# A change to a kernel

A Trainium2 kernel in raw Bass. Each change is traced through the code before it is run; then its result is given, and at the end why.

## The inputs

From the reference program:

~~~python
D_MODEL = 1024
BATCH = 1
SEQ = 256
DEPTH = 1
CHUNK = 64
N_HEADS_A = 4
HEAD_DIM_A = 64
WIDTH_A = N_HEADS_A * 2 * HEAD_DIM_A
Q_BLOCK = 128
N_HEADS_B = 8
HEAD_DIM_B = 64
WIDTH_B = N_HEADS_B * HEAD_DIM_B
N_PREV_CHUNKS = 8
REL_CLIP = 128
IN_COLS = 3 * WIDTH_A + 3 * WIDTH_B + 2 * D_MODEL
N_EXPERTS = 32
TOP_K = 4
D_FF = 1024
SWIGLU_ALPHA = 1.702
SWIGLU_LIMIT = 7.0
EXPERT_BLOCK = 128
DEEPNORM_ALPHA = (2 * DEPTH) ** 0.25
DEEPNORM_BETA = (8 * DEPTH) ** -0.25
LN_EPS = 1e-5
DEPTH_2 = 2
CONV_DIM = D_MODEL // 2
CONV_WIDTH = 3
HG_HEADS = 4
HG_DK = 128
HG_DV = (D_MODEL // 2) // HG_HEADS
HG_FDIM = HG_HEADS * HG_DK
HG_WIDTH = HG_HEADS * HG_DV
SB_HEADS = 16
SB_HEAD_DIM = D_MODEL // SB_HEADS
SB_WIDTH = SB_HEADS * SB_HEAD_DIM
D_FF_2 = 4 * D_MODEL
N_EVEN = (DEPTH_2 + 1) // 2
N_ODD = DEPTH_2 // 2
AB_IN = 3 * CONV_DIM + 2 * HG_FDIM + 2 * HG_WIDTH
AB_MIX = CONV_DIM + HG_WIDTH
EPS = 1e-6
_drawn_inputs = setup_inputs
def setup_inputs(seed=0):
    out = dict(first_inputs(seed))
    for name, value in second_inputs(seed + 1).items():
        if name != "x":
            out[name + "_2"] = value
    return out
def setup_inputs(seed=0):
    import zlib
    import numpy as np
    out = dict(_drawn_inputs(seed))
    spreads = {}
    factors = {'b_gate': 8.0,
     'lambda_q1': 24.707,
     'lambda_k1': 3.845,
     'lambda_q2': 4.682,
     'lambda_k2': 6.963,
     'subln_w': 5.234,
     'rel_bias': 8.0,
     'w_branch_b': 2.9,
     'b_router': 8.0,
     'b_exp_in': 8.0,
     'b_exp_out': 8.0,
     'norm_mix_2': 4.687,
     'norm_mlp_2': 23.16,
     'hg_norm_2': 64.0,
     'lb_logits_2': 7.597,
     'q_norm_2': 200.0,
     'k_norm_2': 200.0,
     'w_qkv_2': 8.0,
     'w_out_c_2': 8.0}
    for name, (base, spread) in spreads.items():
        noise = np.random.default_rng([zlib.crc32(name.encode()), seed]).standard_normal(out[name].shape)
        drawn = base * np.exp(spread * noise) if base else spread * noise
        out[name] = __import__('jax').numpy.asarray(drawn.astype(out[name].dtype))
    for name, factor in factors.items():
        out[name] = (out[name] * factor).astype(out[name].dtype)
    return out
~~~

## The kernel

This version passes the check below. Parts that the changes do not touch are left out, as marked.

~~~python
import math
from contextlib import ExitStack
import concourse.bass as bass
import concourse.mybir as mybir
F32 = mybir.dt.float32
F32R = mybir.dt.float32r
I32 = mybir.dt.int32
ALU = mybir.AluOpType
ACT = mybir.ActivationFunctionType
AX = mybir.AxisListType.X
ds = bass.ds
P = 128
D = 1024
S = 256
TT = S // P
KT = D // P
COLS = 512
CK = 4
RING = 4
# ... lines 20 to 31 left out
E = 32
TOPK = 4
CAP = 64
PASSES = S // CAP
class Core:
    def __init__(self, nc, ctx, dram):
        self.nc, self.ctx, self.dram = nc, ctx, dram
# ... lines 39 to 41 left out
    def sb(self, name, shape, dt=F32, ctx=None):
        return (ctx or self.ctx).enter_context(self.nc.sbuf_tensor(name, shape, dt))
    def sem(self, name):
        return self.ctx.enter_context(self.nc.semaphore(name))
# ... lines 46 to 49 left out
        self.used = c.sem(name + "used")
# ... lines 51 to 60 left out
    c.choice = c.sb("choice", [P, TT, 2, CAP], ctx=c.moe)
    c.slot_number = c.sb("slot_number", [P, SLOTS], ctx=c.moe)
# ... lines 63 to 76 left out
    c.items = Items(c)
def make_split(c, name, ctx):
    c.wh = c.sb("wh" + name, [P, RING, CK, COLS], F32R, ctx=ctx)
    c.wl = c.sb("wl" + name, [P, RING, CK, COLS], F32R, ctx=ctx)
def rows_cols(matrix, row, col):
    return matrix[ds(row, CK * P), ds(col, COLS)].rearrange("(k p) n -> p k n", p=P)
def make(nc, ctx, dram):
    c = Core(nc, ctx, dram)
    c.ident = c.sb("ident", [P, P])
    c.raw = c.sb("raw", [P, RING, CK, COLS])
    with ExitStack() as early:
        c.xth = c.sb("xth", [P, KT, S], F32R, ctx=early)
        c.xtl = c.sb("xtl", [P, KT, S], F32R, ctx=early)
# ... lines 90 to 92 left out
    c.mv = c.sb("mv", [P, TT, 2])
    c.rv = c.sb("rv", [P, TT])
    c.rs = c.sb("rs", [P, TT])
    c.spill = c.sb("spill", [1, PASSES * E + 1], I32)
    c.psum = ctx.enter_context(nc.psum_tensor("banks", [P, 8, COLS], F32))
    c.bank = [c.psum[:, b, :] for b in range(8)]
# ... lines 99 to 101 left out
    c.used = c.sem("used")
    c.rv_ready = c.sem("rv_ready")
    c.rs_ready = c.sem("rs_ready")
    c.turned = c.sem("turned")
    c.xh_ready = c.sem("xh_ready")
    c.xl_ready = c.sem("xl_ready")
# ... lines 108 to 121 left out
def load_chunk(c, sp, n, slot, src, whole=False):
# ... lines 123 to 134 left out
def multiply_last(c, pe, n, slot, k0, banks, xh=None, xl=None, long=False):
# ... lines 136 to 146 left out
def multiply_rows(c, pe, n, slot, k0, banks, first, last, xh=None, xl=None, long=False, turn=None):
    xh, xl = xh or c.xth, xl or c.xtl
    pe.wait_ge(c.low_ready, n + 1)
    for k in range(CK):
        if turn is not None and k % 2 == 0:
            pe.wait_ge(c.xl_ready, turn + (k0 + k) // 2 + 1)
        for m in range(len(banks)):
            toks = slice(m * P, m * P + P)
            for j, (x, w) in enumerate(((xh, c.wh), (xh, c.wl), (xl, c.wh))):
                mm = pe.matmul(banks[m][:, :], x[:, k0 + k, toks], w[:, slot, k],
                               start=first and k == 0 and j == 0, stop=last and k == CK - 1 and j == 2,
                               skip_group_check=long)
    mm.then_inc(c.used, 1)
def multiply_tile(c, pe, n, slot, k0, bank, m, first, done):
    pe.wait_ge(c.low_ready, n + 1)
    toks = slice(m * P, m * P + P)
    for k in range(CK):
        for j, (x, w) in enumerate(((c.xth, c.wh), (c.xth, c.wl), (c.xtl, c.wh))):
            mm = pe.matmul(bank[:, :], x[:, k0 + k, toks], w[:, slot, k], start=first and k == 0 and j == 0,
                           stop=k == CK - 1 and j == 2, skip_group_check=True)
    mm.then_inc(done, 1)
def multiply_cols(c, pe, n, slot, k0, banks, first, last, xh=None, xl=None, turn=None):
# ... lines 169 to 181 left out
def linked(c, dve, ins):
    c.chain += 1
    ins.then_inc(c.vec_step, 1)
    dve.wait_ge(c.vec_step, c.chain)
# ... lines 186 to 199 left out
        last = dve.scalar_tensor_tensor(x[:, m], x[:, m], c.mv[:, m, 0:1], gain, ALU.subtract, ALU.mult)
# ... lines 201 to 203 left out
        last = dve.scalar_tensor_tensor(x[:, m], x[:, m], c.rs[:, m:m + 1], shift, ALU.mult, ALU.add)
    linked(c, dve, last)
def turn_pe(c, pe, v, x, banks, kt=KT):
# ... lines 207 to 212 left out
def turn_columns_pe(c, pe, x, at, banks, kt=4):
# ... lines 214 to 219 left out
def turn_act(c, act, v, banks, kt=KT, at=0):
    for b in range(kt // 2):
        act.wait_ge(c.turned, v + b + 1)
        act.activation(c.xth[:, at + 2 * b:at + 2 * b + 2, :], banks[b][:, :].rearrange("p (k s) -> p k s", k=2),
                       ACT.Copy).then_inc(c.xh_ready, 1)
def turn_dve(c, dve, v, banks, kt=KT, at=0):
    for b in range(kt // 2):
        dve.wait_ge(c.xh_ready, v + b + 1)
        part = slice(at + 2 * b, at + 2 * b + 2)
        dve.tensor_tensor(c.xtl[:, part, :], banks[b][:, :].rearrange("p (k s) -> p k s", k=2),
                          c.xth[:, part, :].bitcast(F32), ALU.subtract).then_inc(c.xl_ready, 1)
def turned_all(c, pe, v, kt=KT):
    pe.wait_ge(c.xl_ready, v + kt // 2)
# ... lines 233 to 238 left out
        self.layer, self.first, self.count, self.bank = layer, first, count, bank
        self.chunks = PANEL * count
        self.W = c.chunk
        c.parts += 1
        self.stored = 16 * c.parts
        self.number = c.parts
        self.sums = sums
        self.rows = rows
# ... lines 247 to 254 left out
GROUP = 32
# ... lines 256 to 261 left out
def keep_busy(c, pe, bank, count):
    for _ in range(count):
        pe.matmul(bank[:, 0:P], c.ident[:, :], c.ident[:, :], start=True, stop=True, skip_group_check=True)
# ... lines 265 to 267 left out
        mm = pe.matmul(c.bank[part.bank][k * GROUP:k * GROUP + GROUP, :],
                       c.silu[:, h * CK + k, PANELS - 1 - p:PANELS - 1 - p + GROUP],
                       rows[:, k], start=j == part.given and (k > 0 or part.given == 0),
                       stop=j == part.chunks - 1, skip_group_check=True)
# ... lines 272 to 314 left out
    W = c.chunk
    panels = 10
    after = panels * 2
    w_in = d["w_in"][0]
    c.qka = c.sb("qka", [P, 2, 4, S], ctx=c.mix)
    c.at = c.sb("at", [P, 2, 512], ctx=c.mix)
# ... lines 321 to 340 left out
    normed = c.sem("normed")
# ... lines 342 to 581 left out
def phase_attend(c):
# ... lines 583 to 598 left out
    block = c.block
    with ExitStack() as local:
# ... lines 601 to 603 left out
        at = c.at
# ... lines 605 to 612 left out
        W, after = part.W, part.chunks - GIVEN
# ... lines 614 to 623 left out
        def _(pe):
# ... lines 625 to 644 left out
            def mix(u):
# ... lines 646 to 649 left out
                for j in range(1 if u < diff else 2):
                    for k in range(TT):
# ... lines 652 to 655 left out
                        else:
                            v0 = (2 * h + j) * 64
                            mm = pe.matmul(c.bank[6][:, j * 64:j * 64 + 64], wt, c.vb[:, k, v0:v0 + 64],
# ... lines 659 to 716 left out
        def _(dve):
# ... lines 718 to 763 left out
            for u in range(units + 2):
# ... lines 765 to 768 left out
                if u == units + 1:
                    dve.sem_inc(c.low_ready, after)
# ... lines 771 to 789 left out
    c.pick = c.sb("pick", [P, TT, E], ctx=c.moe)
    c.weight = c.sb("weight", [P, TT, E], ctx=c.moe)
    c.place = c.sb("place", [P, TT, PASSES, E], ctx=c.moe)
    c.place_of = c.place[:, :, :, :].rearrange("p m b e -> p m (b e)")
def phase_merge(c):
    nc, d = c.nc, c.dram
    W = c.chunk
    after = 8
    w_out = d["w_out"][0]
    st, it = c.moe_ring, c.items
    bias_loaded = c.sem("moe_bias_loaded")
    bias_turned = c.sem("moe_bias_turned")
    ln_loaded = c.sem("ln1_loaded")
    merged = c.sem("merged")
    added = c.sem("added")
# ... lines 805 to 814 stand in the diff
    first = c.first_part
    with ExitStack() as local:
# ... lines 817 to 827 stand in the diff
        number = c.sb("number", [P, E], ctx=local)
        lg = c.sb("lg", [P, TT, E], ctx=local)
        top = c.sb("top", [P, TT, 8], ctx=local)
        index = c.sb("index", [P, TT, 8], mybir.dt.uint32, ctx=local)
        indexf = c.sb("indexf", [P, TT, 8], ctx=local)
        gate = c.sb("gate", [P, TT, TOPK], ctx=local)
# ... lines 834 to 839 stand in the diff
            def expert(n):
# ... lines 841 to 854 left out
            for j in range(2):
# ... lines 856 to 862 stand in the diff
            pool.wait_ge(c.folded, 1)
            pool.memset(ones[:, :], 1.0).then_inc(tri_step, 1)
            pool.wait_ge(tri_step, 1)
            pool.affine_select(out=before[:, :], in_=ones[:, :], compare_op=ALU.is_gt, fill=0.0, base=0,
                               pattern=[[1, P]], channel_multiplier=-1).then_inc(tri_step, 1)
# ... lines 868 to 874 stand in the diff
            for n in range(AHEAD, 4):
                split_high(c, act, W + n, (W + n) // RING + 1, n % RING)
            for j, name in enumerate(("ln1_g", "ln1_b")):
                act.dma_start(norm[:, j, :], d[name][0].partition_broadcast(P)).then_inc(ln_loaded, 16)
            act.dma_start(wr[:, :, :], d["w_router"][0].rearrange("(k p) e -> p k e", p=P)).then_inc(ln_loaded, 16)
            act.dma_start(br[:, :], d["b_router"][0].partition_broadcast(P)).then_inc(ln_loaded, 16)
            split_high(c, act, W + 4, (W + 4) // RING + 1, 4 % RING)
# ... lines 882 to 902 stand in the diff
        def _(dve):
# ... lines 904 to 922 left out
            for m in range(TT):
                if m == 0:
                    dve.wait_ge(half_used, 1)
# ... lines 926 to 928 left out
                linked(c, dve, gated(mg[:, m, COLS:D], m, c.bank[6 + m][:, :], slice(COLS, D)))
                dve.tensor_tensor(mg[:, m, COLS:D], mg[:, m, COLS:D], gb[:, m, :], ALU.add).then_inc(merged, 1)
            split_low(c, dve, W + 5, 5 % RING)
# ... lines 932 to 940 stand in the diff
                                                        c.bank[(4, 0)[h] + m][:, :], ALU.mult, ALU.add))
                return dve.bn_stats(c.stats[:, m, h, :], c.x[:, m, cols])
            def stats(m):
# ... lines 944 to 1013 stand in the diff
                                         ALU.is_gt)
# ... lines 1015 to 1021 stand in the diff
            multiply_rows(c, pe, W + 2, 2 % RING, 0, c.bank[0:2], True, True)
            pe.wait_ge(c.mod_kept, 1)
            multiply_tile(c, pe, W + 3, 3 % RING, 0, c.bank[6], 0, True, half_used)
# ... lines 1025 to 1027 left out
            turned_all(c, pe, 8, 4)
            multiply_rows(c, pe, W + 4, 4 % RING, CK, c.bank[4:6], True, False, long=True)
            pe.wait_ge(merged, 4)
# ... lines 1031 to 1076 stand in the diff
FRONT = 2
HALF = 64
FF = 1024
def first_rows(w, k):
# ... lines 1081 to 1086 stand in the diff
            return c.sem("item_" + signal)
        self.chosen = sem("chosen")
        self.gathered = sem("gathered")
        self.low_rows = sem("low_rows")
        self.high_rows = sem("high_rows")
# ... lines 1092 to 1096 left out
        self.turned = sem("turned")
# ... lines 1098 to 1100 left out
        self.y_kept = sem("y_kept")
        self.combined = sem("combined")
# ... lines 1103 to 1114 stand in the diff
                              c.weight[:, m, ds(expert, 1)], ALU.is_equal, ALU.mult)
    x.then_inc(it.weighed, 1)
def gather_pe(c, pe, it, n, par, count):
    pe.wait_ge(it.chosen, n + 1)
    wide = count * CAP
    for g in range(2):
        bank = c.bank[hid_banks(c, par) + g]
        for k in range(CK):
            kk = g * CK + k
            rows = slice(kk // 2 * 2 * P + kk % 2, kk // 2 * 2 * P + kk % 2 + 2 * P - 1, 2)
            for m in range(TT):
                mm = pe.matmul(bank[:, k * wide:k * wide + wide], c.x[:, m, rows],
                               c.choice[:, m, 0:count, :].rearrange("p a s -> p (a s)"),
                               start=m == 0, stop=m == TT - 1)
        mm.then_inc(it.gathered, 1)
def keep_low_act(c, act, it, n, par, count):
    wide = count * CAP
    act.wait_ge(it.gathered, n * 2 + 1)
    act.copy(c.xs[:, 0:CK, 0:wide], c.bank[hid_banks(c, par)][:, 0:CK * wide].rearrange("p (k s) -> p k s", k=CK)
             ).then_inc(it.low_rows, 1)
def keep_high_dve(c, dve, it, n, par, count):
    wide = count * CAP
    dve.wait_ge(it.gathered, n * 2 + 2)
    dve.tensor_copy(c.xs[:, CK:KT, 0:wide],
                    c.bank[hid_banks(c, par) + 1][:, 0:CK * wide].rearrange("p (k s) -> p k s", k=CK)
                    ).then_inc(it.high_rows, 1)
def rows_ready(pe, it, n):
    pe.wait_ge(it.low_rows, n + 1)
    pe.wait_ge(it.high_rows, n + 1)
# ... lines 1144 to 1148 left out
def keep_back_act(c, act, it, seq, par):
    act.wait_ge(it.back_turned, seq + 1)
    act.wait_ge(it.combined, seq + 1)
    act.copy(c.back[:, :], c.bank[hid_banks(c, par) + 1][:, 0:S]).then_inc(it.back_kept, 1)
def first_layer_pe(c, st, pe, k, slot, laps, par, own):
    pe.wait_ge(st.arrived[slot], laps)
    for r in range(2):
        for pn in range(2):
            for half in range(2):
                at = r * 2 * FF + half * FF + pn * COLS
                mm = pe.matmul(c.bank[hid_banks(c, par) + pn][half * HALF:half * HALF + HALF, :],
                               c.xs[:, 2 * k + r, own * CAP:own * CAP + CAP], st.slots[slot][:, at:at + COLS], start=k == 0 and r == 0,
                               stop=k == FIRST - 1 and r == 1, skip_group_check=True)
    mm.then_inc(st.used, 1)
def second_layer_pe(c, st, pe, j, slot, laps, par, halves=None):
    pe.wait_ge(st.arrived[slot], laps)
    for r in range(4):
        if halves is not None and r == 2:
            pe.wait_ge(halves, 16 * (E * ITEM // EXPERT_SLOTS + 1))
        for half in range(2):
            at = r * D + half * COLS
            mm = pe.matmul(c.bank[hid_banks(c, par)][half * HALF:half * HALF + HALF, :], c.acts[:, 4 * j + r, :],
                           st.slots[slot][:, at:at + COLS], start=j == 0 and r == 0, stop=j == SECONDS - 1 and r == 3,
                           skip_group_check=True)
    mm.then_inc(st.used, 1)
def turn_hidden_pe(c, pe, it, seq, par):
    pe.wait_ge(it.gate_kept, seq + 1)
    pe.wait_ge(it.up_kept, seq + 1)
    for q in range(KT):
        pn, at = q // CK, q % CK
        t = pe.transpose(c.bank[hid_banks(c, par) + pn][:, q % CK * P:q % CK * P + P],
                         c.hid[:, pn, at::CK], c.ident[:, :])
    t.then_inc(it.turned, 1)
def combine_pe(c, pe, it, seq, par, tile_done=None):
    pe.wait_ge(it.y_kept, seq + 1)
    pe.wait_ge(it.back_kept, seq + 1)
    for m in range(TT):
        if m and tile_done is not None:
            mm.then_inc(tile_done, 1)
        for half in range(2):
            rows = slice(half * HALF, half * HALF + HALF)
            mm = pe.matmul(c.bank[2 * m + half], c.back[rows, m * P:m * P + P], c.y[rows, :],
# ... lines 1191 to 1203 left out
def keep_y_act(c, st, act, it, seq, par, used):
    act.wait_ge(st.used, used)
    act.wait_ge(it.combined, seq + 1)
    act.copy(c.y[:, :], c.bank[hid_banks(c, par)]).then_inc(it.y_kept, 1)
def swiglu_dve(c, st, dve, it, seq, par, expert, free):
# ... lines 1209 to 1215 left out
    turned = c.psum[:, b0:b0 + 2, :].rearrange("p b (j x) -> p (b j) x", j=CK)
    def bias(at):
        return c.bias_in[:, ds(expert * 16 + at, 8)].unsqueeze(2).to_broadcast([P, 8, CAP])
    dve.wait_ge(it.turned, seq + 2)
# ... lines 1220 to 1233 left out
CYCLE = 10
# ... lines 1235 to 1244 left out
def phase_experts(c):
    nc, d = c.nc, c.dram
    W = c.chunk
    w1, w2 = d["w_exp_in"][0], d["w_exp_out"][0]
    st, it = c.moe_ring, c.items
    moe_loaded = c.sem("moe_loaded")
    weight_turned = c.sem("weight_turned")
    weight_kept = c.sem("weight_kept")
    c.xs = c.sb("xs", [P, KT, 2 * CAP], ctx=c.exp)
# ... lines 1254 to 1268 left out
    def turns(eng, body):
        with eng.Fori(0, E // CYCLE) as i:
            for u in range(CYCLE):
                body(i * CYCLE + u, i, u, True, True)
    ahead, last = E - 2, E - 1
    first_of_last = used(ahead, FIRST - 1)
# ... lines 1275 to 1281 stand in the diff
    c.last_half = st.arrived[(E * ITEM) % EXPERT_SLOTS]
    def load_spill(eng, name):
# ... lines 1284 to 1293 stand in the diff
                        continue
                    sp.wait_ge(st.used, used(seq, j) - EXPERT_SLOTS)
                    e = seq + 1 if layer == 1 else seq
                    w = (w1 if layer == 1 else w2)[ds(e, 1)].rearrange("a r c -> (a r) c")
                    rows = (first_rows if layer == 1 else second_rows)(w, which)
                    if isinstance(seq, int) and seq == last and j == SECONDS - 1:
# ... lines 1300 to 1302 left out
                        sp.dma_start(st.slots[slot(u, j)][:, 2 * D:4 * D], rows[:, 2 * D:4 * D]
                                     ).then_inc(c.last_half, 16)
                    else:
# ... lines 1306 to 1311 stand in the diff
            for u in range(E % CYCLE):
                seq = E // CYCLE * CYCLE + u
# ... lines 1314 to 1327 stand in the diff
                if par and more:
                    keep_low_act(c, act, it, pair(lap, u + 1), 1 - par, 2)
# ... lines 1330 to 1339 left out
            keep_back_act(c, act, it, last, 1)
# ... lines 1341 to 1350 stand in the diff
                if par and more:
                    keep_high_dve(c, dve, it, pair(lap, u + 1), 1 - par, 2)
                swiglu_dve(c, st, dve, it, seq, par, seq, seq * ITEM + (FIRST - ITEM + FRONT + SECONDS))
                if more:
                    dve.wait_ge(it.back_turned, seq + 1)
# ... lines 1356 to 1362 stand in the diff
            dve.wait_ge(it.back_turned, ahead + 1)
# ... lines 1364 to 1366 left out
        @block.tensor
# ... lines 1368 to 1381 stand in the diff
                for h in range(2):
                    pe.matmul(c.bank[2 * m + h], weight_t[:, m * P:m * P + P], bias_out[h],
# ... lines 1384 to 1389 left out
            def turn(seq, lap, u, more, later):
# ... lines 1391 to 1396 left out
                for j, (layer, which) in enumerate(order_of(more)):
# ... lines 1398 to 1401 left out
                    else:
                        if which == 0:
# ... lines 1404 to 1409 stand in the diff
            for k in range(FIRST):
# ... lines 1411 to 1426 left out
def spill_bodies(c):
# ... lines 1428 to 1430 left out
    it = c.items
    def items(eng, name, body):
        count = eng.alloc_register("spill_seq_" + name)
        eng.reg_mov(count, E)
        with eng.If(c.any_spill[name]):
# ... lines 1436 to 1443 left out
            if name == "pe":
                eng.transpose(c.bank[5][:, 0:P], c.ident[:, :], c.ident[:, :]).then_inc(c.moe_summed, 1)
# ... lines 1446 to 1451 left out
            eng.wait_ge(it.combined, E + 1)
# ... lines 1453 to 1459 stand in the diff
        def body(seq, item, e):
# ... lines 1461 to 1466 left out
    def spill_act(act):
# ... lines 1468 to 1473 left out
        items(act, "act", body)
# ... lines 1475 to 1481 stand in the diff
            keep_up_dve(c, st, dve, it, seq, 0, used(seq, FIRST))
            swiglu_dve(c, st, dve, it, seq, 0, e, used(seq, 0))
        items(dve, "dve", body)
    def spill_pe(pe):
        pe.sem_inc(st.used, SPILL_SLOTS)
# ... lines 1487 to 1512 left out
def modulate_act(c, act, v, banks, layer, j, parts=range(KT // 2)):
    shift = mod_cols(c, layer, 3 * j)
    for b in parts:
        act.wait_ge(c.turned, v + b + 1)
# ... lines 1517 to 1519 left out
        h.then_inc(c.xh_ready, 1)
def halve_dve(c, dve, v, parts=range(KT // 2)):
    for b in parts:
        part = slice(2 * b, 2 * b + 2)
        dve.wait_ge(c.xh_ready, v + b + 1)
        linked(c, dve, dve.tensor_copy(c.xth[:, part, :], c.ht[:, part, :]))
        dve.tensor_tensor(c.xtl[:, part, :], c.ht[:, part, :], c.xth[:, part, :].bitcast(F32), ALU.subtract
                          ).then_inc(c.xl_ready, 1)
def turned_half(pe, c, v, h):
    pe.wait_ge(c.xl_ready, v + 2 * h + 2)
FIRST_RMS = 5
def make_second(c):
    c.gate = c.sb("gate_rows", [P, 2, D], ctx=c.two)
    c.diag = c.sb("diag", [P, TT, P], ctx=c.two)
    c.ht = c.sb("ht", [P, KT, S], ctx=c.two)
    c.gain_cols = c.sb("gain_cols", [P, KT], ctx=c.two)
    c.ss = c.sb("ss2", [P, TT], ctx=c.two)
    c.half_ss = c.sb("half_ss", [P, 2, TT], ctx=c.two)
    c.first_ss = c.sb("first_ss", [P, TT], ctx=c.two)
    c.x_ready = c.sem("x_ready")
    c.squared = c.sem("squared")
    c.h_ready = c.sem("h2_ready")
    c.tile_used = c.sem("tile_used")
    c.tiles = 0
# ... lines 1544 to 1555 left out
def root_tile_act(c, act, v, m):
    act.wait_ge(c.rv_ready, v + 1)
    act.activation(c.rs[:, m:m + 1], c.rv[:, m:m + 1], ACT.Sqrt).then_inc(c.rs_ready, 1)
# ... lines 1559 to 1626 left out
    c.kk = [c.sb("kk0", [P, HG, S], ctx=cm), c.sb("kk1", [P, HG, S], ctx=cm)]
# ... lines 1628 to 1686 left out
    W = c.chunk
# ... lines 1688 to 1690 left out
        at = 2 - p % 2 * 2
# ... lines 1692 to 1725 left out
    part.W = c.chunk + 2 * panels
# ... lines 1727 to 1731 left out
    block = c.block
# ... lines 1733 to 1921 left out
    W = c.chunk + PANEL * SCAN_MOD - BEFORE
# ... lines 1923 to 1930 left out
    block = c.block
    with ExitStack() as local:
        qq, kk, key = c.qq, c.kk, c.key
# ... lines 1934 to 2071 left out
        last = dve.tensor_tensor(c.x[:, m, 0:COLS], c.x[:, m, 0:COLS], c.h[:, m, 0:COLS], ALU.add)
# ... lines 2073 to 2120 left out
    W = c.chunk
# ... lines 2122 to 2125 left out
    block = c.block
# ... lines 2127 to 2236 left out
SD = D // SB
def phase_qkv(c):
    nc, d = c.nc, c.dram
    W = c.chunk
# ... lines 2241 to 2245 left out
    normed = c.sem("head_normed")
# ... lines 2247 to 2254 left out
    c.ones = c.sb("ones_sb", [P, S], ctx=cm)
    block = c.block
# ... lines 2257 to 2345 left out
def phase_stick(c):
    nc, d = c.nc, c.dram
    W = c.chunk + PANEL * STICK_MOD
# ... lines 2349 to 2359 left out
    block = c.block
    with ExitStack() as local:
# ... lines 2362 to 2365 left out
        at = c.sb("weights_t", [P, 2, 512], ctx=local)
# ... lines 2367 to 2379 left out
        def _(pe):
# ... lines 2381 to 2398 left out
            def mix(u):
# ... lines 2400 to 2402 left out
                for j in range(2):
                    for k in range(u % 2 + 1):
                        v0 = (u // 2 * 2 + j) * SD
                        mm = pe.matmul(c.bank[6][:, j * SD:j * SD + SD],
# ... lines 2407 to 2533 left out
def program(nc, dram, out):
    with ExitStack() as ctx:
        c = make(nc, ctx, dram)
        c.moe = ExitStack()
# ... lines 2538 to 2556 stand in the diff
                    make_mlp(c)
# ... lines 2558 to 2578 left out
~~~

## The check

Each version is built for the chip and then run in the instruction-level simulator with its race detector on. The run must end, and the outputs must be finite and agree with the reference within bounds. A version can fail by a data race, a semaphore race, a deadlock, NaN or inf, wrong values, a read of memory that it has not written, or a refusal by the build. The simulator fills memory that was never written with NaN and refuses most reads of bytes that still belong to an earlier tile.

## Change 1, to the kernel above

~~~diff
--- before.py
+++ after.py
@@ -805,10 +805,10 @@
     h_ready = c.sem("h_ready")
     logits_done = c.sem("logits_done")
     logits_kept = c.sem("logits_kept")
-    router_split = c.sem("router_split")
     top_step = c.sem("top_step")
-    picked = c.sem("picked")
+    routed = c.routed = c.sem("routed")
     ranked = c.sem("ranked")
+    c.logits_done = logits_done
     tri_step = c.sem("tri_step")
     block = c.block
     half_used = c.sem("half_used")
@@ -817,11 +817,9 @@
         mg = c.o
         gb = c.at
         norm = c.qka[:, :, :, :].rearrange("p j h s -> p j (h s)")
-        bias_rows = c.o[:, 0, 0:CK * P]
+        bias_rows = c.at[:, 0, :]
+        ht = c.o[:, :, :].rearrange("p m (k s) -> p (m k) s", s=S)
         wr = c.sb("wr", [P, KT, E], ctx=local)
-        wrh = c.sb("wrh", [P, KT, E], F32R, ctx=local)
-        wrl = c.sb("wrl", [P, KT, E], F32R, ctx=local)
-        lt = c.sb("logits_t", [E, S], ctx=local)
         br = c.sb("br", [P, E], ctx=local)
         before = c.sb("before", [P, P], ctx=local)
         ones = c.sb("ones", [P, P], ctx=local)
@@ -834,6 +832,7 @@
         gsum = c.sb("gsum", [P, TT], ctx=local)
         hit = c.sb("hit", [P, TT, TOPK, E], ctx=local)
         spillf = c.sb("spillf", [1, PASSES * E + 1], ctx=local)
+        turned_banks = 6, 2
         c.chunk += after
         @block.sync
         def _(sp):
@@ -856,7 +855,6 @@
                 sp.wait_ge(c.used, W + after - RING + 2 * j + 2)
                 expert(3 + 2 * j)
                 expert(4 + 2 * j)
-            sp.wait_ge(logits_done, 1)
             expert(9)
         @block.gpsimd
         def _(pool):
@@ -868,7 +866,7 @@
             pool.wait_ge(tri_step, 2)
             pool.iota(number[:, :], pattern=[[1, E]], base=0, channel_multiplier=0,
                       allow_small_or_imprecise_dtypes=True).then_inc(tri_step, 1)
-            pool.iota(c.slot_number[:, :], pattern=[[0, 2], [1, CAP]], base=0, channel_multiplier=0,
+            pool.iota(c.slot_number[:, :], pattern=[[0, 2], [1, CAP]], base=1, channel_multiplier=0,
                       allow_small_or_imprecise_dtypes=True).then_inc(tri_step, 1)
         @block.scalar
         def _(act):
@@ -882,21 +880,23 @@
             turn_act(c, act, 8, c.bank[2:4], 4, 4)
             for n in range(4 + 1, 4 + AHEAD):
                 split_high(c, act, W + n, (W + n) // RING + 1, n % RING)
-            act.wait_ge(ln_loaded, 64)
-            act.activation(wrh[:, :, :], wr[:, :, :], ACT.Copy).then_inc(router_split, 1)
             turn_act(c, act, 10, c.bank[6:8], 4, 0)
             act.dma_start(bias_rows, d["b_exp_in"][0].rearrange("e (j f) -> (e j) f", f=CK * P)
                           ).then_inc(bias_loaded, 16)
             for n in range(4 + AHEAD, after):
                 split_high(c, act, W + n, (W + n) // RING + 1, n % RING)
-            for m in range(TT):
-                root_tile_act(c, act, 1 + m, m)
+            def keep_turned(m):
+                for g in range(2):
+                    act.wait_ge(c.turned, 12 + 2 * m + g + 1)
+                    act.copy(ht[:, g * CK:g * CK + CK, m * P:m * P + P],
+                             c.bank[turned_banks[m] + g].rearrange("p (k s) -> p k s", k=CK)).then_inc(c.xh_ready, 1)
+            root_tile_act(c, act, 1, 0)
+            keep_turned(0)
+            root_tile_act(c, act, 2, 1)
             act.wait_ge(bias_turned, 1)
             act.copy(c.bias_in[:, :].rearrange("p (x r) -> p x r", r=CK),
-                     c.bank[2].rearrange("p (r x) -> p x r", r=CK))
-            turn_act(c, act, 12, c.bank[4:8])
-            act.wait_ge(logits_done, 1)
-            act.activation(lt[:, :], c.bank[0][0:E, 0:S], ACT.Copy).then_inc(logits_kept, 1)
+                     c.bank[0].rearrange("p (r x) -> p x r", r=CK))
+            keep_turned(1)
             act.wait_ge(top_step, 1)
             act.activation(gate[:, :, :], gate[:, :, :], ACT.Exp).then_inc(top_step, 1)
         @block.vector
@@ -932,9 +932,6 @@
             turn_dve(c, dve, 10, c.bank[6:8], 4, 0)
             for n in range(6, after):
                 split_low(c, dve, W + n, n % RING)
-            dve.wait_ge(router_split, 1)
-            dve.tensor_tensor(wrl[:, :, :], wr[:, :, :], wrh[:, :, :].bitcast(F32), ALU.subtract
-                              ).then_inc(router_split, 1)
             def residual(m, h):
                 cols = slice(h * COLS, h * COLS + COLS)
                 linked(c, dve, dve.scalar_tensor_tensor(c.x[:, m, cols], c.x[:, m, cols], RES,
@@ -944,70 +941,67 @@
                 linked(c, dve, dve.bn_aggr(c.mv[:, m, :], c.stats[:, m].rearrange("p a b -> p (a b)")))
                 linked(c, dve, dve.tensor_scalar(c.rv[:, m:m + 1], c.mv[:, m, 1:2], EPS_LN, None, ALU.add))
                 dve.reciprocal(c.rv[:, m:m + 1], c.rv[:, m:m + 1]).then_inc(c.rv_ready, 1)
-            dve.wait_ge(c.used, W + 7)
-            for m in range(TT):
-                residual(m, 0)
+            def normed(m):
+                linked(c, dve, dve.scalar_tensor_tensor(c.x[:, m], c.x[:, m], c.mv[:, m, 0:1], norm[:, 0, :],
+                                                        ALU.subtract, ALU.mult))
+                dve.wait_ge(c.rs_ready, 2 + m)
+                dve.scalar_tensor_tensor(c.x[:, m], c.x[:, m], c.rs[:, m:m + 1], norm[:, 1, :], ALU.mult, ALU.add
+                                         ).then_inc(h_ready, 1)
+            def route(m):
+                dve.wait_ge(logits_done, m + 1)
+                dve.tensor_tensor(lg[:, m], c.bank[4][:, m * E:m * E + E], br[:, :], ALU.add).then_inc(logits_kept, 1)
+                dve.wait_ge(logits_kept, m + 1)
+                linked(c, dve, dve.max(top[:, m, :], lg[:, m, :]))
+                linked(c, dve, dve.max_index(index[:, m, :], top[:, m, :], lg[:, m, :]))
+                linked(c, dve, dve.tensor_copy(indexf[:, m, :], index[:, m, :]))
+                if m == 0:
+                    dve.wait_ge(tri_step, 4)
+                linked(c, dve, dve.tensor_tensor(hit[:, m], number[:, :].unsqueeze(1).to_broadcast([P, TOPK, E]),
+                                                 indexf[:, m, 0:TOPK].unsqueeze(2).to_broadcast([P, TOPK, E]),
+                                                 ALU.is_equal))
+                dve.tensor_reduce(c.pick[:, m], hit[:, m].rearrange("p k e -> p e k"), AX, ALU.add).then_inc(routed, 1)
             dve.wait_ge(half_used, 2)
+            residual(0, 0)
+            dve.wait_ge(half_used, 3)
             linked(c, dve, residual(0, 1))
             stats(0)
-            linked(c, dve, dve.scalar_tensor_tensor(c.x[:, 0], c.x[:, 0], c.mv[:, 0, 0:1], norm[:, 0, :],
-                                                    ALU.subtract, ALU.mult))
-            dve.wait_ge(c.rs_ready, 2)
-            dve.scalar_tensor_tensor(c.x[:, 0], c.x[:, 0], c.rs[:, 0:1], norm[:, 1, :], ALU.mult, ALU.add
-                                     ).then_inc(h_ready, 1)
+            dve.wait_ge(ln_loaded, 64)
+            normed(0)
+            dve.wait_ge(c.used, W + 7)
+            residual(1, 0)
             dve.wait_ge(c.used, W + 8)
             linked(c, dve, residual(1, 1))
             stats(1)
-            linked(c, dve, dve.scalar_tensor_tensor(c.x[:, 1], c.x[:, 1], c.mv[:, 1, 0:1], norm[:, 0, :],
-                                                    ALU.subtract, ALU.mult))
-            dve.wait_ge(c.rs_ready, 3)
-            dve.scalar_tensor_tensor(c.x[:, 1], c.x[:, 1], c.rs[:, 1:2], norm[:, 1, :], ALU.mult, ALU.add
-                                     ).then_inc(h_ready, 1)
-            turn_dve(c, dve, 12, c.bank[4:8])
-            dve.wait_ge(logits_done, 2)
-            linked(c, dve, dve.tensor_tensor(lg[:, :, :], c.bank[0][:, S:S + TT * E].rearrange("p (m e) -> p m e", m=TT),
-                                             br[:, :].unsqueeze(1).to_broadcast([P, TT, E]), ALU.add))
-            for m in range(TT):
-                last = dve.max(top[:, m, :], lg[:, m, :])
-            linked(c, dve, last)
-            for m in range(TT):
-                last = dve.max_index(index[:, m, :], top[:, m, :], lg[:, m, :])
-            linked(c, dve, last)
-            linked(c, dve, dve.tensor_copy(indexf[:, :, :], index[:, :, :]))
+            normed(1)
+            dve.sem_inc(c.xl_ready, KT // 2)
+            route(0)
+            route(1)
             dve.tensor_tensor(gate[:, :, :], top[:, :, 0:TOPK], top[:, :, 0:1].to_broadcast([P, TT, TOPK]),
                               ALU.subtract).then_inc(top_step, 1)
+            dve.wait_ge(ranked, 1)
+            dve.wait_ge(routed, TT)
+            for m in range(TT):
+                last = dve.scalar_tensor_tensor(c.place[:, m, 0], c.bank[6][:, m * E:m * E + E], 1.0, c.pick[:, m],
+                                                ALU.add, ALU.mult)
+            linked(c, dve, last)
+            choose(c, dve, (0,), it.chosen)
+            choose(c, dve, (1,), it.chosen, 1)
+            for b in range(1, PASSES):
+                last = dve.tensor_scalar(c.place[:, :, b], c.place[:, :, 0], -float(CAP * b), None, ALU.add)
+            linked(c, dve, last)
+        def weights_dve(dve):
             dve.wait_ge(top_step, 2)
             linked(c, dve, dve.tensor_reduce(gsum[:, :], gate[:, :, :], AX, ALU.add))
             linked(c, dve, dve.reciprocal(gsum[:, :], gsum[:, :]))
             linked(c, dve, dve.tensor_tensor(gate[:, :, :], gate[:, :, :],
                                              gsum[:, :].unsqueeze(2).to_broadcast([P, TT, TOPK]), ALU.mult))
-            dve.wait_ge(tri_step, 3)
-            for m in range(TT):
-                last = dve.tensor_tensor(hit[:, m], number[:, :].unsqueeze(1).to_broadcast([P, TOPK, E]),
-                                         indexf[:, m, 0:TOPK].unsqueeze(2).to_broadcast([P, TOPK, E]), ALU.is_equal)
-            linked(c, dve, last)
-            for m in range(TT):
-                last = dve.tensor_reduce(c.pick[:, m], hit[:, m].rearrange("p k e -> p e k"), AX, ALU.add)
-            last.then_inc(picked, 1)
-            dve.wait_ge(picked, 1)
             for m in range(TT):
                 last = dve.tensor_tensor(hit[:, m], hit[:, m], gate[:, m].unsqueeze(2).to_broadcast([P, TOPK, E]),
                                          ALU.mult)
             linked(c, dve, last)
             for m in range(TT):
                 last = dve.tensor_reduce(c.weight[:, m], hit[:, m].rearrange("p k e -> p e k"), AX, ALU.add)
-            linked(c, dve, last)
-            dve.wait_ge(ranked, 1)
-            for m in range(TT):
-                last = dve.scalar_tensor_tensor(c.place[:, m, 0], c.bank[1][:, m * E:m * E + E], 1.0, c.pick[:, m],
-                                                ALU.add, ALU.mult)
-            linked(c, dve, last)
-            linked(c, dve, dve.tensor_scalar(c.place[:, :, 0], c.place[:, :, 0], -1.0, None, ALU.add))
-            dve.wait_ge(tri_step, 4)
-            choose(c, dve, it, (0, 1))
-            for b in range(1, PASSES):
-                last = dve.tensor_scalar(c.place[:, :, b], c.place[:, :, 0], -float(CAP * b), None, ALU.add)
-            linked(c, dve, last)
+            last.then_inc(routed, 1)
             dve.wait_ge(ranked, 2)
             for b in range(PASSES):
                 last = dve.tensor_scalar(spillf[:, b * E:b * E + E], c.bank[2][0:1, 0:E], float(CAP * b), None,
@@ -1015,7 +1009,9 @@
             linked(c, dve, last)
             linked(c, dve, dve.tensor_reduce(spillf[:, PASSES * E:PASSES * E + 1], spillf[:, E:PASSES * E],
                                              AX, ALU.max))
-            linked(c, dve, dve.tensor_copy(c.spill[:, :], spillf[:, :]))
+            dve.tensor_copy(c.spill[:, :], spillf[:, :]).then_inc(routed, 1)
+            dve.wait_ge(routed, WEIGHTED)
+        c.weights_dve = weights_dve
         @block.tensor
         def _(pe):
             turned_all(c, pe, 6, 4)
@@ -1031,46 +1027,46 @@
             turn_columns_pe(c, pe, mg, 4, c.bank[6:8])
             multiply_rows(c, pe, W + 5, 5 % RING, CK, c.bank[0:2], True, False, long=True)
             turned_all(c, pe, 10, 4)
-            multiply_rows(c, pe, W + 6, 6 % RING, 0, c.bank[4:6], False, True, long=True)
-            multiply_tile(c, pe, W + 7, 7 % RING, 0, c.bank[0], 0, False, half_used)
-            multiply_tile(c, pe, W + 7, 7 % RING, 0, c.bank[1], 1, False, c.used)
+            for m in range(TT):
+                for p in range(2):
+                    multiply_tile(c, pe, W + 6 + p, (6 + p) % RING, 0, c.bank[4 - 4 * p + m], m, False,
+                                  c.used if m else half_used)
             def turn_tile(m):
                 pe.wait_ge(h_ready, m + 1)
                 for k in range(KT):
-                    t = pe.transpose(c.bank[4 + k // 2][:, (k % 2) * S + m * P:(k % 2) * S + m * P + P],
+                    t = pe.transpose(c.bank[turned_banks[m] + k // CK][:, k % CK * P:k % CK * P + P],
                                      c.x[:, m, k * P:k * P + P], c.ident[:, :])
-                    if m == TT - 1 and k % 2:
+                    if k % CK == CK - 1:
                         t.then_inc(c.turned, 1)
-            keep_busy(c, pe, c.bank[3], 6)
+            def logits(m):
+                for k in range(KT):
+                    if k % CK == 0:
+                        pe.wait_ge(c.xh_ready, 12 + 2 * m + k // CK + 1)
+                    mm = pe.matmul(c.bank[4][:, m * E:m * E + E], ht[:, k, m * P:m * P + P], wr[:, k, :],
+                                   start=k == 0, stop=k == KT - 1)
+                mm.then_inc(logits_done, 1)
             turn_tile(0)
+            pe.wait_ge(ln_loaded, 64)
+            keep_busy(c, pe, c.bank[3], 5)
+            logits(0)
             pe.wait_ge(bias_loaded, 16)
             for r in range(CK):
-                t = pe.transpose(c.bank[2][:, r * P:r * P + P], bias_rows[:, r::CK], c.ident[:, :])
+                t = pe.transpose(c.bank[0][:, r * P:r * P + P], bias_rows[:, r::CK], c.ident[:, :])
             t.then_inc(bias_turned, 1)
-            keep_busy(c, pe, c.bank[3], 9)
             turn_tile(1)
-            keep_busy(c, pe, c.bank[3], 6)
-            turned_all(c, pe, 12)
-            pe.wait_ge(router_split, 2)
-            for k in range(KT):
-                for j, (w, x) in enumerate(((wrh, c.xth), (wrl, c.xth), (wrh, c.xtl))):
-                    mm = pe.matmul(c.bank[0][0:E, 0:S], w[:, k, :], x[:, k, :],
-                                   start=k == 0 and j == 0, stop=k == KT - 1 and j == 2)
-            mm.then_inc(logits_done, 1)
+            keep_busy(c, pe, c.bank[5], 2)
             pe.wait_ge(logits_kept, 1)
-            for m in range(TT):
-                mm = pe.transpose(c.bank[0][:, S + m * E:S + m * E + E], lt[:, m * P:m * P + P], c.ident[0:E, 0:E])
-            mm.then_inc(logits_done, 1)
-            keep_busy(c, pe, c.bank[6], 12)
-            pe.wait_ge(picked, 1)
+            logits(1)
+            pe.wait_ge(routed, 1)
             pe.wait_ge(tri_step, 3)
-            pe.matmul(c.bank[1][:, 0:E], before[:, :], c.pick[:, 0], start=True, stop=True)
-            pe.matmul(c.bank[1][:, E:2 * E], before[:, :], c.pick[:, 1], start=True, stop=False)
-            pe.matmul(c.bank[1][:, E:2 * E], ones[:, :], c.pick[:, 0], start=False, stop=True).then_inc(ranked, 1)
+            pe.matmul(c.bank[6][:, 0:E], before[:, :], c.pick[:, 0], start=True, stop=True)
+            pe.matmul(c.bank[6][:, E:2 * E], ones[:, :], c.pick[:, 0], start=True, stop=False)
+            keep_busy(c, pe, c.bank[5], 5)
+            pe.wait_ge(routed, TT)
+            pe.matmul(c.bank[6][:, E:2 * E], before[:, :], c.pick[:, 1], start=False, stop=True).then_inc(ranked, 1)
             pe.matmul(c.bank[2][:, 0:E], ones[:, :], c.pick[:, 0], start=True, stop=False)
             pe.matmul(c.bank[2][:, 0:E], ones[:, :], c.pick[:, 1], start=False, stop=True).then_inc(ranked, 1)
-            keep_busy(c, pe, c.bank[6], 4)
-            gather_pe(c, pe, it, 0, 0, 2)
+            first_gather_pe(c, pe, it, 0)
 ITEM = 6
 FIRST = 4
 SECONDS = 2
@@ -1081,6 +1077,8 @@
     return w[ds(k * 2 * P, 2 * P), :].rearrange("(p r) n -> p (r n)", r=2)
 def second_rows(w, j):
     return w[ds(j * 4 * P, 4 * P), :].rearrange("(p r) n -> p (r n)", r=4)
+WEIGHTED = TT + 1
+SPILL_KNOWN = WEIGHTED + 1
 class Items:
     def __init__(self, c):
         def sem(signal):
@@ -1103,12 +1101,33 @@
         self.step = sem("step")
 def hid_banks(c, par):
     return 4 + 2 * par
-def choose(c, dve, it, items):
+def choose(c, dve, items, chosen, at=0):
     for a, item in enumerate(items):
         for m in range(TT):
-            x = dve.tensor_scalar(c.choice[:, m, a, :], c.slot_number[:, 0:CAP], c.place_of[:, m, ds(item, 1)], None,
-                                  ALU.is_equal)
-    x.then_inc(it.chosen, 1)
+            x = dve.tensor_scalar(c.choice[:, m, at + a, :], c.slot_number[:, 0:CAP], c.place_of[:, m, ds(item, 1)],
+                                  None, ALU.is_equal)
+    x.then_inc(chosen, 1)
+def first_gather_pe(c, pe, it, e):
+    pe.wait_ge(it.chosen, e + 1)
+    for g in range(2):
+        bank = c.bank[hid_banks(c, 1) + g]
+        for k in range(CK):
+            kk = g * CK + k
+            rows = slice(kk // 2 * 2 * P + kk % 2, kk // 2 * 2 * P + kk % 2 + 2 * P - 1, 2)
+            for m in range(TT):
+                mm = pe.matmul(bank[:, k * CAP:k * CAP + CAP], c.x[:, m, rows], c.choice[:, m, e, :],
+                               start=m == 0, stop=m == TT - 1)
+        mm.then_inc(it.gathered, 1)
+def first_low_act(c, act, it, e):
+    act.wait_ge(it.gathered, 2 * e + 1)
+    act.copy(c.xs[:, 0:CK, e * CAP:e * CAP + CAP],
+             c.bank[hid_banks(c, 1)][:, 0:CK * CAP].rearrange("p (k s) -> p k s", k=CK)
+             ).then_inc(it.low_rows, 1)
+def first_high_dve(c, dve, it, e):
+    dve.wait_ge(it.gathered, 2 * e + 2)
+    dve.tensor_copy(c.xs[:, CK:KT, e * CAP:e * CAP + CAP],
+                    c.bank[hid_banks(c, 1) + 1][:, 0:CK * CAP].rearrange("p (k s) -> p k s", k=CK)
+                    ).then_inc(it.high_rows, 1)
 def weigh_dve(c, dve, it, item, expert):
     for m in range(TT):
         x = dve.tensor_scalar(c.weighed[:, m, :], c.slot_number[:, :], c.place_of[:, m, ds(item, 1)],
@@ -1275,7 +1294,7 @@
     second_of_ahead = used(ahead, FIRST + SECONDS - 1)
     second_of_last = used(last, SECONDS - 1)
     def pair(lap, u):
-        return lap * (CYCLE // 2) + u // 2
+        return lap * (CYCLE // 2) + (u // 2 + 1)
     block = c.block
     c.any_spill = {}
     c.tile_summed = c.sem("tile_summed")
@@ -1284,10 +1303,9 @@
         c.any_spill[name] = eng.value_load(c.spill[0:1, PASSES * E:PASSES * E + 1], min_val=0, max_val=1)
     with ExitStack() as local:
         bias_out = [t[0:E, :, :].rearrange("p a s -> p (a s)") for t in (c.gate_half, c.up_half)]
-        weight_t = c.sb("weight_t", [E, S], ctx=local)
+        weight_t = c.y[0:E, 0:S]
         @block.sync
         def _(sp):
-            load_spill(sp, "sp")
             def turn(seq, lap, u, more, later):
                 for j, (layer, which) in enumerate(order_of(more, later)):
                     if isinstance(seq, int) and used(seq, j) <= EXPERT_SLOTS:
@@ -1306,6 +1324,8 @@
                         sp.dma_start(st.slots[slot(u, j)], rows).then_inc(st.arrived[slot(u, j)], 16)
             for u in range(CYCLE):
                 turn(u, 0, u, True, True)
+            sp.wait_ge(c.routed, SPILL_KNOWN)
+            load_spill(sp, "sp")
             with sp.Fori(1, E // CYCLE) as i:
                 for u in range(CYCLE):
                     turn(i * CYCLE + u, i, u, True, True)
@@ -1314,14 +1334,17 @@
                 turn(seq, E // CYCLE, u, seq + 1 < E, seq + 2 < E)
         @block.scalar
         def _(act):
-            keep_low_act(c, act, it, 0, 0, 2)
-            load_spill(act, "act")
+            first_low_act(c, act, it, 0)
+            act.wait_ge(c.logits_done, TT)
             for h in range(2):
                 act.dma_start(bias_out[h], d["b_exp_out"][0][:, h * COLS:h * COLS + COLS]).then_inc(moe_loaded, 16)
+            act.wait_ge(c.routed, SPILL_KNOWN)
+            load_spill(act, "act")
             for j, name in enumerate(("ln2_g", "ln2_b")):
                 act.dma_start(c.ln2[:, j, :], d[name][0].partition_broadcast(P)).then_inc(c.ln2_loaded, 16)
             act.wait_ge(weight_turned, 1)
-            act.copy(weight_t[:, :], c.bank[6][0:E, 0:S]).then_inc(weight_kept, 1)
+            act.copy(weight_t, c.bank[3][0:E, 0:S]).then_inc(weight_kept, 1)
+            first_low_act(c, act, it, 1)
             def turn(seq, lap, u, more, later):
                 par = u % 2
                 keep_gate_act(c, st, act, it, seq, par, seq * ITEM + FIRST)
@@ -1341,10 +1364,13 @@
             keep_y_act(c, st, act, it, last, 1, second_of_last)
         @block.vector
         def _(dve):
-            keep_high_dve(c, dve, it, 0, 0, 2)
+            first_high_dve(c, dve, it, 0)
+            c.weights_dve(dve)
             dve.tensor_scalar(c.res_ident[:, :], c.ident[:, :], RES, None, ALU.mult)
             weigh_dve(c, dve, it, 0, 0)
+            dve.wait_ge(c.routed, SPILL_KNOWN)
             load_spill(dve, "dve")
+            first_high_dve(c, dve, it, 1)
             def turn(seq, lap, u, more, later):
                 par = u % 2
                 keep_up_dve(c, st, dve, it, seq, par, seq * ITEM + FIRST)
@@ -1356,7 +1382,7 @@
                     weigh_dve(c, dve, it, seq + 1, seq + 1)
                 if not par and later:
                     dve.wait_ge(it.gathered, pair(lap, u) * 2 + 2)
-                    choose(c, dve, it, (seq + 2, seq + 3))
+                    choose(c, dve, (seq + 2, seq + 3), it.chosen)
             turns(dve, turn)
             keep_up_dve(c, st, dve, it, ahead, 0, ahead * ITEM + FIRST)
             swiglu_dve(c, st, dve, it, ahead, 0, ahead, used(ahead - 1, FRONT + SECONDS - 1))
@@ -1368,14 +1394,20 @@
         def _(pe):
             for started in (it.turned, it.combined):
                 pe.sem_inc(started, 1)
-            load_spill(pe, "pe")
-            rows_ready(pe, it, 0)
             for k in range(FIRST):
-                if k == 1:
+                if k == 0:
+                    pe.wait_ge(it.low_rows, 1)
+                if k == 2:
+                    pe.wait_ge(it.high_rows, 1)
+                if k == FIRST - 1:
+                    pe.wait_ge(c.routed, WEIGHTED)
                     for m in range(TT):
-                        t = pe.transpose(c.bank[6][0:E, m * P:m * P + P], c.weight[:, m, :], c.ident[:, :])
+                        t = pe.transpose(c.bank[3][0:E, m * P:m * P + P], c.weight[:, m, :], c.ident[:, :])
                     t.then_inc(weight_turned, 1)
                 first_layer_pe(c, st, pe, k, k, 16, 0, 0)
+            pe.wait_ge(c.routed, SPILL_KNOWN)
+            load_spill(pe, "pe")
+            first_gather_pe(c, pe, it, 1)
             pe.wait_ge(moe_loaded, 32)
             pe.wait_ge(weight_kept, 1)
             for m in range(TT):
@@ -1404,6 +1436,7 @@
                             pe.wait_ge(it.hidden, seq + 1)
                             turn_back_pe(c, pe, it, seq, par)
                         second_layer_pe(c, st, pe, which, slot(u, j), laps(lap, u, j), par)
+            rows_ready(pe, it, 1)
             turns(pe, turn)
             lap = E // CYCLE
             turn_hidden_pe(c, pe, it, ahead, 0)
@@ -1453,7 +1486,7 @@
     def laps(seq, j):
         return seq * (16 * ITEM // SPILL_SLOTS) + 16 * (j // SPILL_SLOTS + 1 - E * ITEM // SPILL_SLOTS)
     def gathers(seq):
-        return seq + (E // 2 - E)
+        return seq + (E // 2 + 1 - E)
     def used(seq, n):
         return seq * ITEM + (SPILL_SLOTS + n - E * ITEM)
     def spill_sp(sp):
@@ -1475,7 +1508,7 @@
     def spill_dve(dve):
         def body(seq, item, e):
             dve.wait_ge(it.gathered, gathers(seq) * 2)
-            choose(c, dve, it, (item,))
+            choose(c, dve, (item,), it.chosen)
             dve.wait_ge(it.back_turned, seq)
             weigh_dve(c, dve, it, item, e)
             keep_high_dve(c, dve, it, gathers(seq), 0, 1)
@@ -2538,19 +2571,20 @@
         make_experts(c)
         with ExitStack() as c.mix:
             phase_in(c)
-            with nc.Block() as c.block:
-                phase_attend(c)
-                phase_merge(c)
+            c.mid = nc.Block()
+            c.block = c.mid.__enter__()
+            phase_attend(c)
+            phase_merge(c)
         c.second = c.chunk
         with ExitStack() as c.two:
             with ExitStack() as c.hgrn:
-                with nc.Block() as c.block:
-                    with ExitStack() as c.exp:
-                        phase_experts(c)
-                    c.moe.close()
-                    make_split(c, "2", c.two)
-                    make_second(c)
-                    phase_project_ab(c)
+                with ExitStack() as c.exp:
+                    phase_experts(c)
+                c.moe.close()
+                make_split(c, "2", c.two)
+                make_second(c)
+                phase_project_ab(c)
+                c.mid.__exit__(None, None, None)
                 with nc.Block() as c.block:
                     phase_recur(c)
                     c.hgrn.close()
~~~

### Trace

1. Hunks in order.
- Semaphores: `router_split` and `picked` go; `routed` arrives; `c.logits_done` is exported.
- Merge buffers: `bias_rows` moves from `c.o` to `c.at`; `ht` is a view of `c.o`; `wrh`, `wrl`, `lt` go; `turned_banks = 6, 2`.
- SP: `expert(9)` loses its `logits_done` wait.
- Pool: the `slot_number` base becomes 1.
- ACT: `keep_turned` replaces `turn_act(12)`; the bias copy reads bank 0.
- DVE: `residual`, `normed` and `route` run per tile; `weights_dve` is deferred.
- PE: `multiply_tile` per tile, fp32 logits in bank 4, ranks in bank 6, counts in bank 2, `first_gather_pe` into banks 6 and 7.
- Experts: two single-item gathers, shifted `pair` and `gathers`, later `load_spill`, `weight_t` inside `c.y`, weight transposes in bank 3.
- Program: one block spans attend, merge, experts and project_ab.

2. Chunk order. For m=0 the tiles write bank 4 (W+6) and bank 0 (W+7), each incrementing `half_used`; for m=1 they write banks 5 and 1, each incrementing `c.used`. The earlier bank 6 tile gave `half_used` 1, so 2 means bank 4 and 3 means bank 0. DVE waits 2, 3, `W + 7`, `W + 8` before reading 4, 0, 5, 1, matching `(4, 0)[h] + m`. Chunk W+7 is now needed before W+6 is fully used, but with RING 4 it reuses the slot of W+3, so no cycle arises.

3. Does `expert(9)` overwrite something live? The removed wait protected `xth`/`xtl` in the old logits. The new logits read `ht` and `wr`. The last reader of `xth`/`xtl` is then W+7, and SP's j=1 trip waits for `W + 8 - 4 + 4 = W + 8`. Closed.

4. Turn counters. Before this point `turned`, `xh_ready` and `xl_ready` reach 12. `turn_tile` increments at k=3 and k=7: 13, 14 for tile 0; 15, 16 for tile 1. `keep_turned` waits `12 + 2 * m + g + 1`, the same numbers, and raises `xh_ready` to 16; `logits` waits exactly those. `dve.sem_inc(c.xl_ready, KT // 2)` brings that one to 16. It follows `normed(1)`, which depends on PE having passed the wait for 12, so it cannot satisfy that wait early.

5. Engine cycle? ACT: root 0, keep 0, root 1, bias copy, keep 1. PE: turn 0, logits 0, bias transposes, turn 1, wait `logits_kept` 1, logits 1. DVE: normed 0, residual 1, normed 1 (wait `rs_ready` 3), route 0, route 1. Root 1 precedes the bias wait on ACT, so normed 1 and turn 1 proceed; of these PE steps, route 0 needs only logits 0. No cycle.

6. `ht` and `bias_rows`. `ht` overlays `mg`, whose last reads are the PE transposes giving `turned` 11 and 12; the first `ht` write waits for 13. `bias_rows` overlays `gb`, read before `merged`; its DMA is issued after `turn_act(10)`, downstream of that. `ht` is [P, 8, 256], so each copy moves [P, 4, 128] from a [P, 512] bank. Both logits operands are fp32.

7. Banks. Tile 0 uses 6 and 7, released by `turned_all(10, 4)`. Tile 1 uses 2 and 3, drained by `turned_all(8, 4)`. Bank 0 takes the bias transposes after logits 0, hence after `residual(0, 1)` read it. Logits 1 start in bank 4 only after `logits_kept` 1. `keep_busy` in bank 5 follows h_ready 2, after `residual(1, 0)`. Ranks go to bank 6 after ACT copied tile 0.
The Trainium skill's PSUM page says a `first_mm` clears bits, not data, over the bank's written quadrants. In bank 6 the first group is complete when the second group's start comes, and the interposed `keep_busy` is in bank 5, so the second accumulation survives.

8. Ranking values. `place` is now (rank+1)*pick: rank 0 gives 1, rank 63 gives 64, unpicked gives 0. `slot_number` runs 1..64 twice, so unpicked tokens match nothing; pass 1 subtracts 64, mapping rank 64 to 1 and unpicked to -64. `weigh_dve` uses the same pair of arrays. Values agree.

9. `routed`: route 0 gives 1, route 1 gives 2, weights 3 (`WEIGHTED`), spill 4 (`SPILL_KNOWN`). All increments come from DVE, described by the PSUM page as strict FIFO, so 3 means weights and not spill. SP, ACT, PE and DVE each wait for 4 before `load_spill`. PE's wait for 3 needs DVE past `first_high_dve(0)`, which needs gather 0, issued earlier on PE; DVE's `top_step` 2 needs ACT's Exp, ahead of ACT's `first_low_act`. No cycle.

10. Gather counts. Items 0 and 1 are gathers 0 and 1, giving `gathered` 4, `chosen` 2, and two each of `low_rows` and `high_rows`. At u=0 DVE waits `pair(0,0)*2+2 = 4` and chooses items 2, 3, making `chosen` 3. At u=1 ACT and DVE use `pair(0,2) = 2`, waiting 5 and 6. Middle: `pair(1,0) = 6`, and items 10, 11 are gather 6. Last: 2 + 15 = 17 gathers, numbers 0..16; spill starts at `gathers(32) = 17` and waits `gathered` 34. All agree; the PE turn's own gather call is left out.

11. First gathers. Gather 0 writes bank 6 after `chosen` 1, after DVE's linked read of the ranks there. Gather 1 rewrites 6 and 7 after PE waited `low_rows` 1 and `high_rows` 1. First-layer k=0,1 read `xs` rows 0..3 and k=2,3 read 4..7, matching waits at k=0 and k=2. Item 1's layer follows `rows_ready(pe, it, 1)`, so its banks have been emptied. Item 0 uses banks 4 and 5; bank 4 was last read by route 1, covered by `routed` TT.

12. Weights. Bank 3 transposes follow ACT's tile 1 read. `weight_t` in `c.y` is read by the bias matmuls; `keep_y_act` may find `combined` already 1, but it also waits for `st.used` of the second layer, later on PE than those matmuls. Bank 2 is rewritten after `SPILL_KNOWN`, so DVE's count read is over. Bank 0's ACT read precedes `weight_kept` on ACT.

13. Lost barrier: expert tiles may lie over `c.mix`. `xs` writes wait `gathered`, after `norm`, `ht` and `bias_rows` are finished. The `bias_out` DMA waits `act.wait_ge(c.logits_done, TT)`, after PE's last `ht` and `bias_rows` reads. `ln2` waits `SPILL_KNOWN`. These cover the overlay.

14. Do `gate`, `hit` and `spillf`, read by `weights_dve` after `local` closed, lie under an early expert write? They were allocated above all of `c.mix`. Printed parts of `c.mix` include `qka` 8192, `at` 4096 and the 8192 implied for `c.o`; the other mix and expert allocations are left out, so the totals cannot be formed. Only `xs` and the bias halves are written before `SPILL_KNOWN` with no wait on the weights, about 8 KiB in all, while the other early writes follow `weights_dve` or `weight_turned`. An overlap is therefore not shown. How a longer-lived block treats later rebinding of `c.wh` is also not shown.

15. Weighing: counters, banks and values all close. The riskiest new access is the bias DMA into reused mix bytes, closed by `act.wait_ge(c.logits_done, TT)`. The residual doubt is the placement of the closed merge tiles, with a data race as the alternative. The forecast is a pass.

Verdict before the run: it passes the check (chance of passing: 73 in 100).

### Result

The version passed the check. It also gave the right result on a Trainium2 chip.

## Why change 1 passed

A near version failed with a data race:

~~~text
PsumBankConflict: PSUM bank conflict (core 0): DVE READ(banks) and the earlier PE WRITE(banks) both use PSUM bank 5, partitions 0-31, and nothing orders them: the earlier instruction is PE instruction #1202 and engine DVE is only synchronized with PE instructions through #1195.
Prior Instruction I-4291 :  PE Matmult out=[dt.float32@banks_set+2560:[[4096, 64], [1, 512]]] in=[dt.float32@moe_left_set+2560:[[8192, 128], [1, 512]], dt.float32@xs_set+128:[[1024, 128], [1, 64]]] start_tensor_calc=False stop_tensor_calc=False tile_size=(128, 64) tile_position=(0, 0) 
[cut]
~~~

From that version to this one:

~~~diff
--- before.py
+++ after.py
@@ -1111,5 +1111,5 @@
     pe.wait_ge(it.chosen, e + 1)
     for g in range(2):
-        bank = c.bank[hid_banks(c, e) + g]
+        bank = c.bank[hid_banks(c, 1) + g]
         for k in range(CK):
             kk = g * CK + k
@@ -1122,10 +1122,10 @@
     act.wait_ge(it.gathered, 2 * e + 1)
     act.copy(c.xs[:, 0:CK, e * CAP:e * CAP + CAP],
-             c.bank[hid_banks(c, e)][:, 0:CK * CAP].rearrange("p (k s) -> p k s", k=CK)
+             c.bank[hid_banks(c, 1)][:, 0:CK * CAP].rearrange("p (k s) -> p k s", k=CK)
              ).then_inc(it.low_rows, 1)
 def first_high_dve(c, dve, it, e):
     dve.wait_ge(it.gathered, 2 * e + 2)
     dve.tensor_copy(c.xs[:, CK:KT, e * CAP:e * CAP + CAP],
-                    c.bank[hid_banks(c, e) + 1][:, 0:CK * CAP].rearrange("p (k s) -> p k s", k=CK)
+                    c.bank[hid_banks(c, 1) + 1][:, 0:CK * CAP].rearrange("p (k s) -> p k s", k=CK)
                     ).then_inc(it.high_rows, 1)
 def weigh_dve(c, dve, it, item, expert):
~~~

The tightest place is the start of item 0's first layer. PE waits only for `low_rows` at `k == 0` and for `high_rows` at `k == 2`, yet `first_layer_pe` with `par` 0 writes both banks 4 and 5 from k=0. This is safe because the first gathers use `hid_banks(c, 1)`, banks 6 and 7, so `first_high_dve` reads bank 7.

The near version used `hid_banks(c, e)`. For e=0 that put the gather in banks 4 and 5. The message names a PE write at `banks_set+2560`, bank 5, with weights at `moe_left_set+2560` and rows at `xs_set+128`: k=0, r=1, first half, second panel. The DVE instruction is cut off; it is likely the `tensor_copy` in `first_high_dve` for item 0. DVE waits on the gather (likely #1195), and nothing makes PE wait for that copy before k=2. #1202 fits the seventh matmul afterwards.

The rule comes from the message and the PSUM page of the Trainium skill: two engines touching one bank and quadrant must be ordered. Rewriting banks 6 and 7 for item 1 is safe, since both waits precede `first_gather_pe(c, pe, it, 1)`.

The trace in hindsight. The forecast was right. Step 11 decided it: gathers in banks 6 and 7, item 0's layer in 4 and 5, `low_rows` and `high_rows` both awaited before gather 1. It did not say that the bank choice is what makes the late `high_rows` wait legal, and step 15 named the bias DMA as riskiest instead. The result settles, for the simulator, step 14's doubts about the closed merge tiles and the longer block. Step 14 rested on left-out allocations, and step 3's account of what the removed wait protected, like step 10's pair gathers in the PE turn, on left-out lines.

To carry over. When a wait for one engine's PSUM evacuation is moved later in a matmul loop, list every bank the earlier trips write and check that the engine still evacuating reads none of them.
